# A change to a kernel

A Trainium2 kernel in raw Bass. Each change is traced through the code before it is run; then its result is given, and at the end why.

## The inputs

From the reference program:

~~~python
D_MODEL = 1024
BATCH = 1
SEQ = 256
DEPTH = 1
DEC_BATCH = 1
DEC_SEQ = 64
PAST_LEN = 512
CHUNK = 64
HEAD_DIM = 64
MIX_DIM = D_MODEL
ATT_DIM = MIX_DIM // 2
N_HEADS = ATT_DIM // HEAD_DIM
N_KV_HEADS = max(1, N_HEADS // 4)
Q_PER_KV = N_HEADS // N_KV_HEADS
KV_DIM = N_KV_HEADS * HEAD_DIM
CONV_DIM = MIX_DIM - ATT_DIM
CONV_W = 3
WINDOW = 128
WIN_CHUNKS = WINDOW // CHUNK
IN_DIM = ATT_DIM + 2 * KV_DIM + 3 * CONV_DIM
SPLITS = (ATT_DIM, ATT_DIM + KV_DIM, ATT_DIM + 2 * KV_DIM,
          ATT_DIM + 2 * KV_DIM + CONV_DIM, ATT_DIM + 2 * KV_DIM + 2 * CONV_DIM)
N_EXPERTS = 32
TOP_K = 4
D_FF = D_MODEL
SWIGLU_LIMIT = 7.0
SWIGLU_ALPHA = 1.702
ROW_BLOCK = 128
EPS = 1e-6
NEG = -1e30
kernel_name = 'hybrid_swa_sink_shortconv_moe_stream_step'
_drawn_inputs = setup_inputs
def setup_inputs(seed: int = 0) -> dict:
    key = jax.random.key(seed)
    ks = jax.random.split(key, 19)
    win_cache = min(WINDOW, PAST_LEN)
    def nrm(k, shape, scale=1.0):
        return jax.random.normal(k, shape, jnp.float32) * scale
    return {
        'x_prompt': nrm(ks[0], (BATCH, SEQ, D_MODEL)),
        'x_sample': nrm(ks[1], (DEC_BATCH, DEC_SEQ, D_MODEL)),
        'cache_k': nrm(ks[2], (DEPTH, DEC_BATCH, win_cache, N_KV_HEADS, HEAD_DIM)),
        'cache_v': nrm(ks[3], (DEPTH, DEC_BATCH, win_cache, N_KV_HEADS, HEAD_DIM)),
        'state_conv': nrm(ks[4], (DEPTH, DEC_BATCH, CONV_W - 1, CONV_DIM)),
        'norm1_g': 1.0 + nrm(ks[5], (DEPTH, D_MODEL), 0.1),
        'w_in': nrm(ks[6], (DEPTH, D_MODEL, IN_DIM), D_MODEL ** -0.5),
        'q_norm_g': 1.0 + nrm(ks[7], (DEPTH, HEAD_DIM), 0.1),
        'k_norm_g': 1.0 + nrm(ks[8], (DEPTH, HEAD_DIM), 0.1),
        'sinks': nrm(ks[9], (DEPTH, N_HEADS), 1.0),
        'conv_w': nrm(ks[10], (DEPTH, CONV_W, CONV_DIM), CONV_W ** -0.5),
        'w_out': nrm(ks[11], (DEPTH, MIX_DIM, D_MODEL), MIX_DIM ** -0.5),
        'norm2_g': 1.0 + nrm(ks[12], (DEPTH, D_MODEL), 0.1),
        'w_router': nrm(ks[13], (DEPTH, D_MODEL, N_EXPERTS), D_MODEL ** -0.5),
        'b_router': nrm(ks[14], (DEPTH, N_EXPERTS), 0.01),
        'w_gu': nrm(ks[15], (DEPTH, N_EXPERTS, D_MODEL, 2 * D_FF), D_MODEL ** -0.5),
        'b_gu': nrm(ks[16], (DEPTH, N_EXPERTS, 2 * D_FF), 0.01),
        'w_down': nrm(ks[17], (DEPTH, N_EXPERTS, D_FF, D_MODEL), D_FF ** -0.5),
        'b_down': nrm(ks[18], (DEPTH, N_EXPERTS, D_MODEL), 0.01),
    }
def setup_inputs(seed=0):
    import zlib
    import numpy as np
    out = dict(_drawn_inputs(seed))
    spreads = {}
    factors = {'q_norm_g': 2.719, 'sinks': 8.0, 'b_gu': 8.0, 'b_down': 8.0}
    for name, (base, spread) in spreads.items():
        noise = np.random.default_rng([zlib.crc32(name.encode()), seed]).standard_normal(out[name].shape)
        drawn = base * np.exp(spread * noise) if base else spread * noise
        out[name] = __import__('jax').numpy.asarray(drawn.astype(out[name].dtype))
    for name, factor in factors.items():
        out[name] = (out[name] * factor).astype(out[name].dtype)
    return out
~~~

## The kernel

This version passes the check below. Parts that the changes do not touch are left out, as marked.

~~~python
from contextlib import ExitStack
import concourse.bass as bass
from concourse import mybir
ALU = mybir.AluOpType
ACT = mybir.ActivationFunctionType
AX = mybir.AxisListType
F32 = mybir.dt.float32
F32R = mybir.dt.float32r
I32 = mybir.dt.int32
P = 128
CHUNK = 64
HEAD_DIM = 64
TOP_K = 4
# ... lines 14 to 16 left out
CAP = 64
NO_LOGIT = 3.0e38
def hybrid_layer_kernel(nc, x_prompt, x_sample, cache_k, cache_v, state_conv, norm1_g, w_in, q_norm_g,
# ... lines 20 to 22 left out
    SEQ, D = x_prompt.shape[1:]
    DEC = x_sample.shape[1]
    IN_DIM = w_in.shape[2]
    NH = sinks.shape[1]
# ... lines 27 to 29 left out
    CONV = conv_w.shape[2]
    CW = conv_w.shape[1]
    WIN = cache_k.shape[2]
    NE = w_router.shape[2]
    FF = w_down.shape[2]
    KT = D // P
    FT = FF // P
    CT = CONV // P
    TOK = SEQ + DEC
    NT = 3
    TT = [(0, P), (P, P), (2 * P, DEC)]
    HALF = D // 2
    QT = ATT // P
    NCH = TOK // CHUNK
    SAMPLE = NCH - 1
# ... lines 45 to 48 left out
    FLAT = 2 * FF
# ... lines 50 to 52 left out
    RAW, SPLIT = 8, 4
# ... lines 54 to 57 left out
    with ctx:
        def sb(name, shape, dt=F32):
            return ctx.enter_context(nc.sbuf_tensor(name, shape, dt))
        class Region:
# ... lines 62 to 66 left out
            def put(self, name, *shape, dt=F32, at=None, rows=P):
                size = 4
                for d in shape:
                    size *= d
                at = self.at if at is None else at
                assert at % 32 == 0 and at + size <= self.size, (self.name, name, at + size)
                self.at = at + -(-size // 32) * 32
                return nc.alloc_sbuf_tensor_at(name, [rows, *shape], dt, offset=self.base + at)
        def sem(name):
            return ctx.enter_context(nc.semaphore(name))
        ps = ctx.enter_context(nc.psum_tensor("ps", [P, 8, 512], F32))
        V_G1, V_CONV, V_QG, V_KG = 0, KT, KT + CW * CT, KT + CW * CT + 1
        V_STATE = V_KG + 1
        NV = V_STATE + (CW - 1) * CT
        raw_region = Region("raw_region", (RAW - 1) * FLAT * 4 + (ATT + CONV) // P * TOK * 4)
        raw = raw_region.put("raw", RAW, FLAT)
# ... lines 83 to 85 left out
        split_region = Region("split_region", 2 * SPLIT * FLAT * 4)
        w_hi = split_region.put("w_hi", SPLIT, FLAT, dt=F32R)
# ... lines 88 to 90 left out
        qk_sq = split_region.put("qk_sq", 1 + QT, TOK)
        qT = split_region.put("qT", NCH, NH // NKV, CHUNK)
        kT = split_region.put("kT", TOK)
        w_b = split_region.put("w_b", KT, CONV)
# ... lines 95 to 109 stand in the diff
        ge = work_region.put("ge", FT, CAP, at=work_region.at - FT * 2 * CAP * 4)
        sg = work_region.put("sg", FT, CAP)
        y_hi = work_region.put("y_hi", 2, D, dt=F32R)
# ... lines 113 to 119 left out
        bias_rows = work_region.put("bias_rows", 2 * FF, rows=NE)
        UW = SEQ + DEC + 2 * (CW - 1)
        uT = work_region.put("uT", CT, UW)
        ident = sb("ident", [P, P])
        ones = sb("ones", [P, P])
        before = sb("before", [P, P])
# ... lines 126 to 130 left out
        sink_row = sb("sink_row", [P, NH])
        sink = sb("sink", [P, NH // 2])
        b_rt = sb("b_rt", [P, NE])
        b_guT = sb("b_guT", [P, 2 * FT, NE])
# ... lines 135 to 142 left out
        smx = sb("smx", [P, 8, 4])
        st = sb("st", [P, 4, NT])
        lg = sb("lg", [P, NT, NE])
        top8 = sb("top8", [P, NT, 8])
        top4 = sb("top4", [P, NT, 8])
        left = sb("left", [P, NT, NE])
        sel = sb("sel", [P, NT, NE])
        neg_top = sb("neg_top", [P, NT])
        gates = sb("gates", [P, NT, NE])
        gsum = sb("gsum", [P, NT])
        rank = sb("rank", [P, NT, NE])
        counts = sb("counts", [P, NE], I32)
        most = sb("most", [P, 1])
        most_i = sb("most_i", [P, 1], I32)
        gate_col = sb("gate_col", [P, NT, 2])
# ... lines 158 to 166 stand in the diff
        y_stored = sem("y_stored")
        zeroed, consts, eps_set, heads_set = sem("zeroed"), sem("consts"), sem("eps_set"), sem("heads_set")
        router_set, conv_pad = sem("router_set"), sem("conv_pad")
        x_sumsq, x_std, x_rstd, x_scaled = (sem(n) for n in ("x_sumsq", "x_std", "x_rstd", "x_scaled"))
        vec_turned, vec_ready = sem("vec_turned"), sem("vec_ready")
        bias_turned, bias_ready = sem("bias_turned"), sem("bias_ready")
        x_turned, xnT_ready = sem("x_turned"), sem("xnT_ready")
        qk_done, qk_squared, head_ss, head_std, head_rstd, qk_ready = (sem(n) for n in (
            "qk_done", "qk_squared", "head_ss", "head_std", "head_rstd", "qk_ready"))
        v_done, v_ready = sem("v_done"), sem("v_ready")
        bch_done, c_copied, u_ready, cv_step, conv_mixed = (sem(n) for n in (
            "bch_done", "c_copied", "u_ready", "cv_step", "conv_mixed"))
        sink_set, scores_done, smx_step, smx_neg, exp_done, probs_ready = (sem(n) for n in (
            "sink_set", "scores_done", "smx_step", "smx_neg", "exp_done", "probs_ready"))
        probs_turned, probsT_ready, att_done, att_mixed = (sem(n) for n in (
# ... lines 182 to 187 left out
        route, top_ready, gexp_done, sel_ready, ranked, rank_ready = (sem(n) for n in (
            "route", "top_ready", "gexp_done", "sel_ready", "ranked", "rank_ready"))
        counts_ready = sem("counts_ready")
# ... lines 191 to 202 left out
        B_VEC = 5
# ... lines 204 to 214 left out
        RK = ps[:, 6, 0:(NT + 1) * NE].rearrange("p (t e) -> p t e", t=NT + 1)
# ... lines 216 to 223 left out
        class Chunk:
            def __init__(self, e, c):
                self.e, self.c = e, c
                self.whole = c == CH - 1
                if isinstance(e, int):
                    even, par = e - e % 2, e % 2
                    place = CH * e + c + (DNC if e == 0 else 0) - (GUC if e == NE else 0)
                    assert DNC <= place < LAST
                    self.raw, self.split = place % RAW, place % SPLIT
                    turn = place // RAW
                    self.nth = place - DNC
                    was_whole = lambda ago: place - ago >= CH and (place - ago) % CH == CH - 1
                else:
                    i, par = e
                    self.e = 2 * i + par
                    self.raw, self.split = (CH * par + c) % RAW, (CH * par + c) % SPLIT
                    turn = i * (2 * CH // RAW) + (CH * par + c) // RAW
                    self.nth = i * (2 * CH) + (CH * par + c - DNC)
                    was_whole = lambda ago: (c - ago) % CH == CH - 1
                self.arrivals = turn + 1 - (1 if self.raw < DNC else 0)
                self.reload = isinstance(e, tuple) or self.nth >= RAW
                self.resplit = isinstance(e, tuple) or self.nth >= SPLIT
                self.free_raw = self.nth - RAW + 1
                self.free_split = self.nth - SPLIT + 1 - (SPLIT if was_whole(SPLIT) else 0)
# ... lines 248 to 253 stand in the diff
            def __init__(self, n, e, c):
                self.e, self.raw, self.split = e, c % RAW, c % SPLIT
# ... lines 256 to 264 left out
        def slot(ring, q):
            return ring[:, (q - DNC) % RAW, :]
# ... lines 267 to 289 left out
        def _(sp):
            def load(ch):
                if ch.reload:
                    sp.wait_ge(chunk_used if ch.after_whole else split_done, ch.free_raw)
# ... lines 294 to 298 left out
                sp.dma_start(dst, src).then_inc(raw_in[ch.raw], 16)
            def step_loads(e, which=range(CH)):
                for c in which:
                    ch = Chunk(e, c)
                    if c >= GUC:
                        ch.e = ch.e - 1
                    load(ch)
# ... lines 306 to 314 stand in the diff
                             ).then_inc(wo_in, 16)
            sp.dma_start(w_o[:, QT:MIX, :],
                         w_out[0, ATT:ATT + CONV, :].rearrange("(j p) n -> p j n", p=P)).then_inc(wo_in, 16)
            step_loads(0, range(3))
            sp.wait_ge(bch_done, 3 * CT)
            step_loads(0, range(3, RAW - 1))
            sp.wait_ge(out_done, 2 * NT)
# ... lines 322 to 331 left out
            sp.wait_ge(y_ready, 1)
            sp.dma_start(y_prompt.rearrange("b (t p) d -> p (b t) d", p=P), x[:, 0:2, :]).then_inc(y_stored, 16)
            sp.dma_start(y_sample[0], x[0:DEC, 2, :]).then_inc(y_stored, 16)
            sp.wait_ge(y_stored, 32)
# ... lines 336 to 352 stand in the diff
            pool.affine_select(out=ident[:, :], in_=ident[:, :], compare_op=ALU.not_equal, fill=1.0,
                               base=0, pattern=[[-1, P]], channel_multiplier=1).then_inc(consts, 1)
            pool.affine_select(out=before[:, :], in_=ones[:, :], compare_op=ALU.is_gt, fill=0.0,
                               base=0, pattern=[[1, P]], channel_multiplier=-1).then_inc(consts, 1)
# ... lines 357 to 372 stand in the diff
            pool.dma_start(rows_of(new_v_sample)[roll:WIN, :], v_nat[0:DEC, 2, :]).then_inc(kv_stored, 16)
# ... lines 374 to 379 stand in the diff
            pool.wait_ge(out_done, 2 * NT)
            pool.dma_start(b_dn[:, :], b_down[0]).then_inc(b_down_in, 16)
        @block.tensor
# ... lines 383 to 392 stand in the diff
                for k in range(KT):
# ... lines 394 to 404 stand in the diff
                pe.wait_ge(qk_squared, i + 1)
                if i == 0:
                    pe.wait_ge(heads_set, 5)
                if i < 2:
                    pe.wait_ge(bias_ready, 1)
# ... lines 410 to 413 left out
            for i in range(1 + QT):
                if i == 2:
                    pe.wait_ge(vec_ready, 2)
                for k in range(KT):
# ... lines 418 to 423 stand in the diff
                for k in range(KT):
                    last = mm(ps[0:n, V_BANK, t * P:t * P + KV], xnT[:, k, t0:t0 + n], w_qkv[:, k, ATT + KV:QKV],
                              start=(k == 0), stop=(k == KT - 1))
            last.then_inc(v_done, 1)
            sum_squares(QT)
            def scores(c):
# ... lines 430 to 435 left out
                for b in range(4):
                    g, jp = b // 2, b % 2
                    half = slice(g * HEAD_DIM, (g + 1) * HEAD_DIM)
# ... lines 439 to 452 left out
            def turn_probs(c):
# ... lines 454 to 458 left out
                for b in range(4):
                    for tile, _, k1 in key_tiles(c):
                        last = nc.tensor.transpose(PT[0:k1, tile, b * P:(b + 1) * P],
                                                   probs[:, b, tile * P:tile * P + k1], ident[:, :])
                last.then_inc(probs_turned, 1)
# ... lines 464 to 469 stand in the diff
                for b in range(4):
                    g, jp = b // 2, b % 2
                    cols = slice(g * HEAD_DIM, (g + 1) * HEAD_DIM)
# ... lines 473 to 480 left out
            def turn_keys():
                pe.wait_ge(v_ready, 2)
                nc.tensor.transpose(KO[:, 0, :], kT[:, SEQ - WIN:SEQ], ident[:, :])
                nc.tensor.transpose(KO[0:DEC, 1, :], kT[:, SEQ:TOK], ident[:, :]).then_inc(k_turned, 1)
            for n in range(3 * CT):
# ... lines 486 to 503 left out
                last.then_inc(bch_done, 1)
# ... lines 505 to 513 left out
            pe.wait_ge(u_ready, CT)
            pe.wait_ge(probsT_ready, NCH)
            for s, at in enumerate((SEQ, UW - (CW - 1))):
                for j in range(CT):
                    last = nc.tensor.transpose(ps[0:CW - 1, s, j * P:(j + 1) * P], uT[:, j, at:at + CW - 1],
# ... lines 519 to 530 stand in the diff
                    last.then_inc(out_done, 1)
            def logits(t):
                _, n = TT[t]
# ... lines 534 to 540 stand in the diff
                    out = ps[:, k // 4, (k % 4) * P:(k % 4) * P + n]
                    last = nc.tensor.transpose(out, hn[0:n, t, k * P:(k + 1) * P], ident[0:n, 0:n])
                last.then_inc(hn_turned, 1)
                pe.wait_ge(hnT_ready, t + 1)
                for k in range(KT):
                    last = mm(LG[0:n, t, :], hnT[:, k, 0:n], w_rt[:, k, :], start=(k == 0), stop=(k == KT - 1))
                last.then_inc(logits_done, 1)
# ... lines 548 to 562 stand in the diff
                for k in tiles:
                    for t, (_, m) in enumerate(TT):
                        last = mm(XE[:, k, :], hn[0:m, t, k * P:(k + 1) * P], oh[0:m, t, :, 0, :],
                                  start=(t == 0), stop=(t == NT - 1))
                if KT - 1 in tiles:
                    last.then_inc(gathered, 1)
            def gate_up(chunks, s, between=None):
                for k, ch in enumerate(chunks):
                    pe.wait_ge(split_done, ch.nth + 1)
                    for w in (w_hi, w_lo):
                        for n in range(FLAT // 512):
                            last = mm(GU[:, n, :], xhl[:, s, k, :], w[:, ch.split, n * 512:(n + 1) * 512],
                                      start=(k == 0 and w is w_hi), stop=(k == KT - 1 and w is w_lo),
                                      skip_group_check=True)
                    last.then_inc(chunk_used, 1)
                    if between:
                        between(k)
            def down(n, chunks, between=None):
                pe.wait_ge(he_ready, n + 1)
                for m, ch in enumerate(chunks):
# ... lines 583 to 586 left out
                    for a in range(FPC):
                        for half in range(2):
# ... lines 589 to 594 left out
                            for w in (w_hi, w_lo):
                                last = mm(Y[:, cols], he[:, FPC * m + a, :], w[:, ch.split, w_cols],
                                          start=(m == 0 and a == 0 and w is w_hi),
                                          stop=(m == DNC - 2 and a == FPC - 1 and w is w_lo),
                                          skip_group_check=True)
# ... lines 600 to 620 left out
            def scatter(i, u, experts=(0, 1)):
                t, half = u // 2, u % 2
# ... lines 623 to 677 left out
            def spread_b_down():
                pe.wait_ge(gatesT_ready, 1)
                pe.wait_ge(b_down_in, 16)
                for u in range(2 * NT):
                    t, half = u // 2, u % 2
                    t0, m = t * P, TT[t][1]
                    if u >= 2:
# ... lines 685 to 692 stand in the diff
            even(0, 0, 0)
            spread_b_down()
# ... lines 695 to 720 left out
                    scatter(i, u, (0,))
            further_rounds(pe, again)
# ... lines 723 to 728 stand in the diff
                if t:
                    act.wait_ge(x_sumsq, t)
                A(junk[0:n, :], x[0:n, t, :], ACT.Square, accum_out=st[0:n, 0, t:t + 1]).then_inc(x_sumsq, 1)
# ... lines 732 to 739 stand in the diff
            def root_head(i):
                act.wait_ge(head_ss, i + 1)
                A(qk_sq[:, i, :], ps[:, SS_BANK[i % 2], 0:TOK], ACT.Sqrt, bias=eps[:, :], scale=1.0 / HEAD_DIM
# ... lines 743 to 748 stand in the diff
            nc.scalar.copy(v_nat[:, 0:2, :].rearrange("p t n -> p (t n)"), ps[:, V_BANK, 0:2 * P]).then_inc(v_ready, 1)
            nc.scalar.copy(v_nat[0:DEC, 2, :], ps[0:DEC, V_BANK, 2 * P:3 * P]).then_inc(v_ready, 1)
            root_head(QT)
            def exps(c):
                off, n = key_window(c)
                act.wait_ge(smx_neg, 2 * (c + 1))
                for b in range(4):
                    A(probs[:, b, off:off + n], SC[:, b, off:off + n], ACT.Exp, bias=smx[:, 2, b:b + 1],
                      scale=HEAD_DIM ** -0.5, accum_out=smx[:, 4, b:b + 1]).then_inc(exp_done, 1)
                A(smx[:, 5, :], smx[:, 3, :], ACT.Exp).then_inc(exp_done, 1)
# ... lines 759 to 768 left out
            for n in range(3 * CT):
# ... lines 770 to 779 left out
                elif n == 1:
                    act.wait_ge(k_turned, 1)
                    nc.scalar.copy(k_out[:, 0, :], KO[:, 0, :]).then_inc(k_out_ready, 1)
                    nc.scalar.copy(k_out[0:DEC, 1, :], KO[0:DEC, 1, :]).then_inc(k_out_ready, 1)
            act.wait_ge(u_turned, 1)
            for s in range(2):
                nc.scalar.copy(u_out[:, s, :], ps[0:CW - 1, s, :]).then_inc(u_out_ready, 1)
            def rms_h(t):
                _, n = TT[t]
                act.wait_ge(h_ready, 2 * (t + 1))
                if t:
                    act.wait_ge(h_sumsq, t)
                A(junk_h[0:n, :], x[0:n, t, :], ACT.Square, accum_out=st[0:n, 0, t:t + 1]).then_inc(h_sumsq, 1)
# ... lines 793 to 798 stand in the diff
                if t:
                    act.wait_ge(logits_done, t)
                nc.scalar.copy(hnT[:, :, 0:n], ps[:, 0:2, :].rearrange("p a (k t) -> p (a k) t", t=P)[:, :, 0:n]
                               ).then_inc(hnT_ready, 1)
# ... lines 803 to 821 stand in the diff
                    last = nc.scalar.copy(xhl[:, s, :, 0:CAP], XE[:, :, s * CAP:(s + 1) * CAP])
                last.then_inc(xh_ready, 1)
            def copy_gu(n, last_chunk):
                act.wait_ge(chunk_used, last_chunk.nth + 1)
                nc.scalar.copy(gu_sb[:, :], GU.rearrange("p a n -> p (a n)")).then_inc(gu_copied, 1)
# ... lines 827 to 829 left out
            def split_hh(n):
                act.wait_ge(h_ready2, n + 1)
                nc.scalar.copy(he[:, :, 0:CAP], ue[:, :, :]).then_inc(hh_ready, 1)
            def copy_ohT(i, experts=(0, 1)):
# ... lines 834 to 836 left out
                nc.scalar.copy(gate_row[:, 0:len(experts)], OT[:, 0:len(experts), NT * P]).then_inc(ohT_ready, 1)
# ... lines 838 to 840 left out
            def step(e, at, par, nxt, i=None):
# ... lines 842 to 852 left out
                for c in ahead(par, nxt):
                    split_hi(Chunk(nxt, c))
                    if par and c == 1:
                        split_xh(i + 1)
                if not first:
# ... lines 858 to 870 stand in the diff
            step(1, 1, 1, 2, i=0)
            with act.Fori(1, PAIRS - 1) as i:
# ... lines 873 to 893 left out
        def _(dve):
# ... lines 895 to 897 left out
            for g in range(2):
                half = slice(g * CAP, (g + 1) * CAP)
# ... lines 900 to 902 left out
            for g in range(2):
                half = slice(g * HEAD_DIM, (g + 1) * HEAD_DIM)
# ... lines 905 to 908 left out
            for t, (_, n) in enumerate(TT):
                dve.wait_ge(x_std, t + 1)
                V.reciprocal(st[0:n, 2, t:t + 1], st[0:n, 1, t:t + 1]).then_inc(x_rstd, 1)
# ... lines 912 to 914 left out
            dve.wait_ge(vec_turned, 2)
            V.tensor_copy(vec[:, :], ps[:, B_VEC, 0:NV]).then_inc(vec_ready, 1)
            V.tensor_copy(ckT[:, :], ps[:, B_VEC, P:2 * P]).then_inc(vec_ready, 1)
            dve.wait_ge(vec_ready, 1)
            for t, (t0, n) in enumerate(TT):
                dve.wait_ge(x_turned, t + 1)
                per = KT // len(XT_BANK[t])
                for i, bank in enumerate(XT_BANK[t]):
                    g = vec[:, V_G1 + i * per:V_G1 + (i + 1) * per].unsqueeze(2).to_broadcast([P, per, n])
                    V.tensor_tensor(xnT[:, i * per:(i + 1) * per, t0:t0 + n],
                                    ps[:, bank, 0:per * n].rearrange("p (k t) -> p k t", t=n), g, ALU.mult
# ... lines 926 to 936 stand in the diff
                dve.wait_ge(head_rstd, i + 1)
                if i == 0:
                    V.scalar_tensor_tensor(out=kT[:, :], in0=ps[:, QK_BANK[i], 0:TOK], scalar=vec[:, V_KG:V_KG + 1],
                                           in1=qk_sq[:, i, :], op0=ALU.mult, op1=ALU.mult).then_inc(qk_ready, 1)
                    continue
                for a in range(2):
                    head = 2 * (i - 1) + a
                    g, j = head // (NH // NKV), head % (NH // NKV)
                    src = slice(a * HEAD_DIM, (a + 1) * HEAD_DIM)
                    by_chunk = lambda ap: ap.rearrange("p (c t) -> p c t", t=CHUNK)
                    last = V.scalar_tensor_tensor(
# ... lines 948 to 953 stand in the diff
                dve.wait_ge(scores_done, c + 1)
                if c == 0:
                    dve.wait_ge(sink_set, 2)
                V.tensor_reduce(smx[:, 0, :], SC[:, :, off:off + n], AX.X, ALU.max).then_inc(smx_step, 1)
                dve.wait_ge(smx_step, S + 1)
                V.scalar_tensor_tensor(out=smx[:, 1, :], in0=smx[:, 0, :], scalar=HEAD_DIM ** -0.5, in1=sink[:, :],
                                       op0=ALU.mult, op1=ALU.max).then_inc(smx_step, 1)
                dve.wait_ge(smx_step, S + 2)
                V.tensor_scalar(smx[:, 2, :], smx[:, 1, :], -1.0, None, ALU.mult).then_inc(smx_neg, 1)
                V.tensor_tensor(smx[:, 3, :], sink[:, :], smx[:, 1, :], ALU.subtract).then_inc(smx_neg, 1)
                dve.wait_ge(exp_done, 5 * (c + 1))
                V.tensor_tensor(smx[:, 6, :], smx[:, 4, :], smx[:, 5, :], ALU.add).then_inc(smx_step, 1)
                dve.wait_ge(smx_step, S + 3)
                V.reciprocal(smx[:, 7, :], smx[:, 6, :]).then_inc(smx_step, 1)
# ... lines 968 to 993 left out
            def gate_conv(j):
                dve.wait_ge(bch_done, 3 * j + 3)
# ... lines 996 to 998 left out
                V.tensor_tensor(mixT[:, QT + j, SEQ:TOK], B[:, SEQ:TOK], cv[:, SEQ + CW - 1:], ALU.mult
                                ).then_inc(conv_mixed, 1)
            for n in range(3 * CT):
# ... lines 1002 to 1007 left out
                if n % 2 == 1 and n >= 3:
                    c = (n - 3) // 2
# ... lines 1010 to 1016 stand in the diff
                    V.tensor_tensor(x[0:n, t, cols], ps[0:n, OUT_BANK[t][half], :], x[0:n, t, cols], ALU.add
                                    ).then_inc(h_ready, 1)
                dve.wait_ge(h_std, t + 1)
                V.reciprocal(st[0:n, 2, t:t + 1], st[0:n, 1, t:t + 1]).then_inc(h_rstd, 1)
                dve.wait_ge(h_rstd, t + 1)
                V.scalar_tensor_tensor(out=hn[0:n, t, :], in0=x[0:n, t, :], scalar=st[0:n, 2, t:t + 1],
                                       in1=g2[0:n, :], op0=ALU.mult, op1=ALU.mult).then_inc(hn_ready, 1)
            n_route = [0]
            def then(ins):
# ... lines 1026 to 1059 stand in the diff
                dve.wait_ge(hi_done, ch.nth + 1)
                V.tensor_tensor(w_lo[:, ch.split, :], slot(raw, ch.raw), w_hi[:, ch.split, :], ALU.subtract
                                ).then_inc(split_done, ch.counts)
            def mark_rows(i, e, experts=(0, 1)):
                for s in experts:
                    V.tensor_tensor(oh[:, :, s, :, :], row_ids[:, :].unsqueeze(1).unsqueeze(1).to_broadcast([P, NT, 2, CAP]),
# ... lines 1066 to 1071 stand in the diff
                    last = V.tensor_tensor(xhl[:, s, :, CAP:], XE[:, :, s * CAP:(s + 1) * CAP], xhl[:, s, :, 0:CAP],
                                           ALU.subtract)
                last.then_inc(xl_ready, 1)
            def gate_and_up(n, e):
                bias = lambda f0: b_guT[:, f0:f0 + FT, bass.ds(e, 1)].to_broadcast([P, FT, CAP])
                dve.wait_ge(folded, n + 1)
                V.tensor_tensor(ge[:, :, :], TU[:, 0], bias(0), ALU.add).then_inc(g_biased, 1)
                V.tensor_tensor(ue[:, :, :], TU[:, 1], bias(FT), ALU.add).then_inc(u_biased, 1)
# ... lines 1080 to 1083 left out
            def hidden(n):
                dve.wait_ge(sig_ready, n + 1)
                V.tensor_tensor(ge[:, :, :], ge[:, :, :], sg[:, :, :], ALU.mult).then_inc(gs_ready, 1)
# ... lines 1087 to 1097 left out
            def add_rows(done, told, base, units=range(2 * NT)):
                for u in units:
                    t, half = u // 2, u % 2
                    _, m = TT[t]
# ... lines 1102 to 1105 left out
            def step(e, at, par, nxt, i=None, last=False):
# ... lines 1107 to 1123 left out
                for c in ahead(par, nxt):
                    split_lo(Chunk(nxt, c))
                    if par and c == 1:
# ... lines 1127 to 1138 stand in the diff
                step(2 * i, (i, 0), 0, (i, 1))
                step(2 * i + 1, (i, 1), 1, (i + 1, 0), i=i)
# ... lines 1141 to 1147 left out
            def next_round(q):
                V.tensor_scalar(row_ids[:, :], row_ids[:, :], float(CAP), None, ALU.add).then_inc(round_set, 1)
# ... lines 1150 to 1187 left out
~~~

## The check

Each version is built for the chip and then run in the instruction-level simulator with its race detector on. The run must end, and the outputs must be finite and agree with the reference within bounds. A version can fail by a data race, a semaphore race, a deadlock, NaN or inf, wrong values, a read of memory that it has not written, or a refusal by the build. The simulator fills memory that was never written with NaN and refuses most reads of bytes that still belong to an earlier tile.

## Change 1, to the kernel above

~~~diff
--- before.py
+++ after.py
@@ -95,15 +95,16 @@
         ck_nat = split_region.put("ck_nat", KV)
         cv_nat = split_region.put("cv_nat", KV)
         vec_rows = split_region.put("vec_rows", P, rows=NV)
-        hnT = split_region.put("hnT", KT, P, at=0)
-        g2 = split_region.put("g2", D)
-        w_rt = split_region.put("w_rt", KT, NE)
-        probsT = split_region.put("probsT", 2, 512)
+        probsT = split_region.put("probsT", 2, 512, at=0)
         k_out = split_region.put("k_out", 2, KV)
         c_sb = split_region.put("c_sb", TOK)
-        junk_h = split_region.put("junk_h", D)
         v_nat = split_region.put("v_nat", NT, KV)
         assert split_region.at <= KT * QKV * 4
+        hnT = split_region.put("hnT", KT, P, at=(SPLIT - 1) * FLAT * 4)
+        g2 = split_region.put("g2", D)
+        w_rt = split_region.put("w_rt", KT, NE, at=(2 * SPLIT - 1) * FLAT * 4)
+        junk_h = split_region.put("junk_h", D)
+        sel_sum = split_region.put("sel_sum", NT + 1, NE)
         work_region = Region("work_region", 46144)
         xhl = work_region.put("xhl", 2, KT, 2 * CAP, dt=F32R)
         he = work_region.put("he", FT, 2 * CAP, dt=F32R)
@@ -158,9 +159,8 @@
         gate_row = sb("gate_row", [P, 2])
         x_in = [sem(f"x_in{t}") for t in range(2)]
         wqkv_in, wch_in, wb_in, wo_in = sem("wqkv_in"), sem("wch_in"), sem("wb_in"), sem("wo_in")
-        b_down_in = sem("b_down_in")
-        vec_in, bias_in, cache_in, bcast_in, wrt_in = (sem(n) for n in (
-            "vec_in", "bias_in", "cache_in", "bcast_in", "wrt_in"))
+        b_down_in, sink_in, router_in = sem("b_down_in"), sem("sink_in"), sem("router_in")
+        vec_in, bias_in, ck_in, cv_in = (sem(n) for n in ("vec_in", "bias_in", "ck_in", "cv_in"))
         raw_in = [sem(f"raw_in{q}") for q in range(RAW)]
         hi_done, split_done, chunk_used = sem("hi_done"), sem("split_done"), sem("chunk_used")
         kv_stored = sem("kv_stored")
@@ -248,6 +248,7 @@
                 self.after_whole = was_whole(RAW)
                 self.counts = 2 if was_whole(1) else 1
         AHEAD = [SPLIT - 1, SPLIT]
+        EARLY = SPLIT - 1
         def ahead(par, nxt):
             return range(AHEAD[par]) if nxt != NE else range(GUC, GUC + AHEAD[par] - 1)
         class LateChunk:
@@ -306,9 +307,10 @@
             sp.dma_start(x[:, 0:2, :], x_prompt.rearrange("b (t p) d -> p (b t) d", p=P)).then_inc(x_in[0], 16)
             sp.dma_start(x[0:DEC, 2, :], x_sample[0]).then_inc(x_in[1], 16)
             sp.dma_start(w_qkv[:, :, :], in_dram[:, :, 0:QKV]).then_inc(wqkv_in, 16)
+            sp.wait_ge(bias_in, 16)
+            sp.wait_ge(sink_in, 16)
             sp.dma_start(w_chc[:, :, :], in_dram[:, :, QKV + CONV:IN_DIM]).then_inc(wch_in, 16)
             sp.dma_start(w_b[:, :, :], in_dram[:, :, QKV:QKV + CONV]).then_inc(wb_in, 16)
-            sp.wait_ge(bias_turned, 1)
             for g in range(2):
                 sp.dma_start(w_o[g * HEAD_DIM:(g + 1) * HEAD_DIM, 0:QT, :],
                              w_out[0, g * ATT // 2:(g + 1) * ATT // 2, :].rearrange("(j p) n -> p j n", p=HEAD_DIM)
@@ -336,17 +338,6 @@
             sp.wait_ge(kv_stored, 8 * 16)
         @block.gpsimd
         def _(pool):
-            rows = vec_rows
-            pool.dma_start(rows[V_G1:V_G1 + KT, :], norm1_g.rearrange("l (k p) -> (l k) p", p=P)).then_inc(vec_in, 16)
-            pool.dma_start(rows[V_CONV:V_CONV + CW * CT, :],
-                           conv_w.rearrange("l w (c p) -> (l w c) p", p=P)).then_inc(vec_in, 16)
-            for g in range(2):
-                half = slice(g * HEAD_DIM, (g + 1) * HEAD_DIM)
-                pool.dma_start(rows[V_QG:V_QG + 1, half], q_norm_g).then_inc(vec_in, 16)
-                pool.dma_start(rows[V_KG:V_KG + 1, half], k_norm_g).then_inc(vec_in, 16)
-            pool.dma_start(rows[V_STATE:NV, :],
-                           state_conv.rearrange("l b r (c p) -> (l b r c) p", p=P)).then_inc(vec_in, 16)
-            pool.dma_start(ck_nat[:, :], cache_k[0, 0].rearrange("t h d -> t (h d)")).then_inc(cache_in, 16)
             pool.memset(ident[:, :], 0.0).then_inc(zeroed, 1)
             pool.memset(ones[:, :], 1.0).then_inc(zeroed, 1)
             pool.wait_ge(zeroed, 2)
@@ -357,16 +348,11 @@
             pool.iota(row_ids[:, :], pattern=[[1, CAP]], base=0, channel_multiplier=0,
                       allow_small_or_imprecise_dtypes=True).then_inc(consts, 1)
             pool.dma_start(bias_rows[:, :], b_gu[0]).then_inc(bias_in, 16)
-            pool.dma_start(sink_row[:, :], sinks.to_broadcast([P, NH])).then_inc(bcast_in, 16)
-            pool.dma_start(cv_nat[:, :], cache_v[0, 0].rearrange("t h d -> t (h d)")).then_inc(cache_in, 16)
-            pool.wait_ge(v_done, 1)
-            pool.dma_start(g2[:, :], norm2_g.to_broadcast([P, D])).then_inc(bcast_in, 16)
-            pool.dma_start(b_rt[:, :], b_router.to_broadcast([P, NE])).then_inc(bcast_in, 16)
-            pool.dma_start(w_rt[:, :, :], w_router.rearrange("l (k p) e -> p (l k) e", p=P)).then_inc(wrt_in, 16)
             roll = WIN - DEC
             rows_of = lambda a: a[0, 0].rearrange("t h d -> t (h d)")
-            pool.wait_ge(cache_in, 32)
+            pool.wait_ge(ck_in, 16)
             pool.dma_start(rows_of(new_k_sample)[0:roll, :], ck_nat[DEC:WIN, :]).then_inc(kv_stored, 16)
+            pool.wait_ge(cv_in, 16)
             pool.dma_start(rows_of(new_v_sample)[0:roll, :], cv_nat[DEC:WIN, :]).then_inc(kv_stored, 16)
             pool.wait_ge(v_ready, 2)
             pool.dma_start(rows_of(new_v_prompt), v_nat[:, 1, :]).then_inc(kv_stored, 16)
@@ -374,6 +360,10 @@
             pool.wait_ge(k_out_ready, 2)
             pool.dma_start(rows_of(new_k_prompt), k_out[:, 0, :]).then_inc(kv_stored, 16)
             pool.dma_start(rows_of(new_k_sample)[roll:WIN, :], k_out[0:DEC, 1, :]).then_inc(kv_stored, 16)
+            pool.wait_ge(bch_done, 3 * CT)
+            pool.dma_start(g2[:, :], norm2_g.to_broadcast([P, D])).then_inc(router_in, 16)
+            pool.dma_start(b_rt[:, :], b_router.to_broadcast([P, NE])).then_inc(router_in, 16)
+            pool.dma_start(w_rt[:, :, :], w_router.rearrange("l (k p) e -> p (l k) e", p=P)).then_inc(router_in, 16)
             pool.wait_ge(u_out_ready, 2)
             pool.dma_start(new_conv_prompt[0, 0], u_out[:, 0, :]).then_inc(kv_stored, 16)
             pool.dma_start(new_conv_sample[0, 0], u_out[:, 1, :]).then_inc(kv_stored, 16)
@@ -383,10 +373,6 @@
         def _(pe):
             mm = nc.tensor.matmul
             pe.wait_ge(consts, 3)
-            pe.wait_ge(vec_in, 16 * 7)
-            nc.tensor.transpose(ps[:, B_VEC, 0:NV], vec_rows[:, :], ident[0:NV, 0:NV]).then_inc(vec_turned, 1)
-            pe.wait_ge(cache_in, 32)
-            nc.tensor.transpose(ps[:, B_VEC, P:2 * P], ck_nat[:, :], ident[:, :]).then_inc(vec_turned, 1)
             for t, (_, n) in enumerate(TT):
                 pe.wait_ge(x_scaled, t + 1)
                 per = KT // len(XT_BANK[t])
@@ -394,11 +380,17 @@
                     out = ps[:, XT_BANK[t][k // per], (k % per) * n:(k % per + 1) * n]
                     last = nc.tensor.transpose(out, hn[0:n, t, k * P:(k + 1) * P], ident[0:n, 0:n])
                 last.then_inc(x_turned, 1)
-            pe.wait_ge(bias_in, 16)
-            for f in range(2 * FT):
-                last = nc.tensor.transpose(ps[:, 6, f * NE:(f + 1) * NE], bias_rows[:, f * P:(f + 1) * P],
-                                           ident[0:NE, 0:NE])
-            last.then_inc(bias_turned, 1)
+                if t == 0:
+                    pe.wait_ge(vec_in, 16 * 7)
+                    nc.tensor.transpose(ps[:, B_VEC, 0:NV], vec_rows[:, :], ident[0:NV, 0:NV]).then_inc(vec_turned, 1)
+                    pe.wait_ge(ck_in, 16)
+                    nc.tensor.transpose(ps[:, B_VEC, P:2 * P], ck_nat[:, :], ident[:, :]).then_inc(vec_turned, 1)
+            def turn_biases():
+                pe.wait_ge(bias_in, 16)
+                for f in range(2 * FT):
+                    last = nc.tensor.transpose(ps[:, 6, f * NE:(f + 1) * NE], bias_rows[:, f * P:(f + 1) * P],
+                                               ident[0:NE, 0:NE])
+                last.then_inc(bias_turned, 1)
             pe.wait_ge(xnT_ready, len(TT) + 2)
             pe.wait_ge(wqkv_in, 16)
             def sum_squares(i):
@@ -418,6 +410,8 @@
                     cols = w_qkv[:, k, ATT:ATT + KV] if i == 0 else w_qkv[:, k, (i - 1) * P:i * P]
                     last = mm(ps[:, QK_BANK[i], 0:TOK], cols, xnT[:, k, :], start=(k == 0), stop=(k == KT - 1))
                 last.then_inc(qk_done, 1)
+                if i == 0:
+                    turn_biases()
                 if i >= 1:
                     sum_squares(i - 1)
             for t, (t0, n) in enumerate(TT):
@@ -464,6 +458,8 @@
             def attend(c):
                 pe.wait_ge(probsT_ready, c + 1)
                 pe.wait_ge(v_ready, 2)
+                if c == SAMPLE:
+                    pe.wait_ge(cv_in, 16)
                 if c >= 1:
                     pe.wait_ge(att_mixed, c)
                 parts = key_tiles(c)
@@ -519,12 +515,12 @@
                                                ident[:, :])
             last.then_inc(u_turned, 1)
             pe.wait_ge(wo_in, 48)
-            def project_out(t):
+            def project_out(t, halves=(0, 1)):
                 t0, n = TT[t]
                 if t == 0:
                     pe.wait_ge(att_mixed, NCH)
                     pe.wait_ge(conv_mixed, CT)
-                for half in range(2):
+                for half in halves:
                     for j in range(MIX):
                         last = mm(ps[0:n, OUT_BANK[t][half], :], mixT[:, j, t0:t0 + n],
                                   w_o[:, j, half * HALF:(half + 1) * HALF], start=(j == 0), stop=(j == MIX - 1))
@@ -534,7 +530,7 @@
                 pe.wait_ge(hn_ready, t + 1)
                 if t == 0:
                     pe.wait_ge(u_out_ready, 2)
-                    pe.wait_ge(wrt_in, 16)
+                    pe.wait_ge(router_in, 48)
                 else:
                     pe.wait_ge(hnT_ready, t)
                 for k in range(KT):
@@ -548,15 +544,14 @@
             project_out(0)
             project_out(1)
             logits(0)
-            project_out(2)
+            project_out(2, (0,))
             logits(1)
+            project_out(2, (1,))
             logits(2)
-            pe.wait_ge(sel_ready, 1)
-            for t in range(NT + 1):
-                for s in range(min(t, NT - 1) + 1):
-                    last = mm(RK[:, t, :], before[:, :] if s == t else ones[:, :], sel[:, s, :],
-                              start=(s == 0), stop=(s == min(t, NT - 1)))
-            last.then_inc(ranked, 1)
+            pe.wait_ge(sel_ready, NT)
+            mm(RK[:, :, :], ones[:, :], sel_sum[:, :, :], start=True, stop=False, skip_group_check=True)
+            mm(RK[:, 0:NT, :], before[:, :], sel[:, :, :], start=False, stop=True, skip_group_check=True
+               ).then_inc(ranked, 1)
             def gather(i, tiles=range(KT)):
                 if 0 in tiles:
                     pe.wait_ge(oh_ready, i + 1)
@@ -685,8 +680,8 @@
                         pe.wait_ge(b_added, u - 1)
                     mm(ps[0:m, 6 + half, :], gatesT[:, t0:t0 + m], b_dn[:, half * HALF:(half + 1) * HALF],
                        start=True, stop=True).then_inc(b_spread, 1)
+            gather(0)
             pe.wait_ge(rank_ready, 1)
-            gather(0)
             for t in range(NT):
                 last = nc.tensor.transpose(ps[0:NE, 7, t * P:(t + 1) * P], gates[:, t, :], ident[:, :])
             last.then_inc(gates_turned, 1)
@@ -723,6 +718,19 @@
         @block.scalar
         def _(act):
             A = nc.scalar.activation
+            rows = vec_rows
+            act.dma_start(rows[V_G1:V_G1 + KT, :], norm1_g.rearrange("l (k p) -> (l k) p", p=P)).then_inc(vec_in, 16)
+            act.dma_start(rows[V_CONV:V_CONV + CW * CT, :],
+                           conv_w.rearrange("l w (c p) -> (l w c) p", p=P)).then_inc(vec_in, 16)
+            for g in range(2):
+                half = slice(g * HEAD_DIM, (g + 1) * HEAD_DIM)
+                act.dma_start(rows[V_QG:V_QG + 1, half], q_norm_g).then_inc(vec_in, 16)
+                act.dma_start(rows[V_KG:V_KG + 1, half], k_norm_g).then_inc(vec_in, 16)
+            act.dma_start(rows[V_STATE:NV, :],
+                           state_conv.rearrange("l b r (c p) -> (l b r c) p", p=P)).then_inc(vec_in, 16)
+            act.dma_start(ck_nat[:, :], cache_k[0, 0].rearrange("t h d -> t (h d)")).then_inc(ck_in, 16)
+            act.dma_start(cv_nat[:, :], cache_v[0, 0].rearrange("t h d -> t (h d)")).then_inc(cv_in, 16)
+            act.dma_start(sink_row[:, :], sinks.to_broadcast([P, NH])).then_inc(sink_in, 16)
             act.wait_ge(eps_set, 1)
             for t, (_, n) in enumerate(TT):
                 act.wait_ge(x_in[t // 2], 16)
@@ -732,8 +740,6 @@
                 act.wait_ge(x_sumsq, t + 1)
                 A(st[0:n, 1, t:t + 1], st[0:n, 0, t:t + 1], ACT.Sqrt, bias=eps[0:n, :], scale=1.0 / D
                   ).then_inc(x_std, 1)
-            act.wait_ge(bias_turned, 1)
-            nc.scalar.copy(b_guT[:, :, :].rearrange("p f e -> p (f e)"), ps[:, 6, :]).then_inc(bias_ready, 1)
             def square_head(i):
                 act.wait_ge(qk_done, i + 1)
                 A(qk_sq[:, i, :], ps[:, QK_BANK[i], 0:TOK], ACT.Square).then_inc(qk_squared, 1)
@@ -743,6 +749,9 @@
                   ).then_inc(head_std, 1)
             for i in range(1 + QT):
                 square_head(i)
+                if i == 0:
+                    act.wait_ge(bias_turned, 1)
+                    nc.scalar.copy(b_guT[:, :, :].rearrange("p f e -> p (f e)"), ps[:, 6, :]).then_inc(bias_ready, 1)
                 if i:
                     root_head(i - 1)
             act.wait_ge(v_done, 1)
@@ -793,6 +802,13 @@
                 act.wait_ge(h_sumsq, t + 1)
                 A(st[0:n, 1, t:t + 1], st[0:n, 0, t:t + 1], ACT.Sqrt, bias=eps[0:n, :], scale=1.0 / D
                   ).then_inc(h_std, 1)
+            def split_hi(ch):
+                if ch.whole:
+                    return
+                act.wait_ge(raw_in[ch.raw], 16 * ch.arrivals)
+                if ch.resplit:
+                    act.wait_ge(chunk_used, ch.free_split)
+                nc.scalar.copy(w_hi[:, ch.split, :], slot(raw, ch.raw)).then_inc(hi_done, ch.counts)
             def copy_hnT(t):
                 _, n = TT[t]
                 act.wait_ge(hn_turned, t + 1)
@@ -803,19 +819,17 @@
             rms_h(0)
             rms_h(1)
             copy_hnT(0)
+            act.wait_ge(kv_stored, 8 * 16)
+            act.wait_ge(conv_mixed, CT)
+            act.wait_ge(att_mixed, NCH)
+            for c in range(EARLY):
+                split_hi(Chunk(0, c))
+            copy_hnT(1)
             rms_h(2)
-            copy_hnT(1)
             copy_hnT(2)
             act.wait_ge(top_ready, 1)
             for t in range(NT):
                 A(gates[:, t, :], lg[:, t, :], ACT.Exp, bias=neg_top[:, t:t + 1]).then_inc(gexp_done, 1)
-            def split_hi(ch):
-                if ch.whole:
-                    return
-                act.wait_ge(raw_in[ch.raw], 16 * ch.arrivals)
-                if ch.resplit:
-                    act.wait_ge(chunk_used, ch.free_split)
-                nc.scalar.copy(w_hi[:, ch.split, :], slot(raw, ch.raw)).then_inc(hi_done, ch.counts)
             def split_xh(i, experts=(0, 1)):
                 act.wait_ge(gathered, i + 1)
                 for s in experts:
@@ -858,13 +872,9 @@
                     split_yh(e - 1, 1 - par, Chunk(at, CH - 1))
                 else:
                     act.wait_ge(gates_turned, 1)
+            split_xh(0)
             act.wait_ge(rank_ready, 1)
-            act.wait_ge(kv_stored, 8 * 16)
-            split_hi(Chunk(0, 0))
-            split_hi(Chunk(0, 1))
-            split_xh(0)
-            split_hi(Chunk(0, 2))
-            split_hi(Chunk(0, 3))
+            split_hi(Chunk(0, EARLY))
             act.wait_ge(gates_turned, 1)
             nc.scalar.copy(gatesT[:, :], ps[0:NE, 7, 0:NT * P]).then_inc(gatesT_ready, 1)
             step(0, 0, 0, 1)
@@ -926,11 +936,6 @@
                                     ).then_inc(xnT_ready, 1)
             V.tensor_copy(uT[:, :, SEQ + CW - 1:SEQ + 2 * (CW - 1)],
                           vec[:, V_STATE:NV].rearrange("p (r c) -> p c r", r=CW - 1)).then_inc(conv_pad, 1)
-            dve.wait_ge(bcast_in, 48)
-            for a in range(2):
-                half = slice(a * CHUNK, (a + 1) * CHUNK)
-                V.tensor_copy(sink[half, :], sink_row[half, :].rearrange("p (b a) -> p a b", a=2)[:, a, :]
-                              ).then_inc(sink_set, 1)
             for i in range(1 + QT):
                 dve.wait_ge(head_std, i + 1)
                 V.reciprocal(qk_sq[:, i, :], qk_sq[:, i, :]).then_inc(head_rstd, 1)
@@ -948,6 +953,11 @@
                         out=qT[g * HEAD_DIM:(g + 1) * HEAD_DIM, :, j, :], in0=by_chunk(ps[src, QK_BANK[i], 0:TOK]),
                         scalar=vec[src, V_QG:V_QG + 1], in1=by_chunk(qk_sq[src, i, :]), op0=ALU.mult, op1=ALU.mult)
                 last.then_inc(qk_ready, 1)
+            dve.wait_ge(sink_in, 16)
+            for a in range(2):
+                half = slice(a * CHUNK, (a + 1) * CHUNK)
+                V.tensor_copy(sink[half, :], sink_row[half, :].rearrange("p (b a) -> p a b", a=2)[:, a, :]
+                              ).then_inc(sink_set, 1)
             def softmax(c):
                 off, n = key_window(c)
                 S = 4 * c
@@ -1010,7 +1020,8 @@
                     dve.wait_ge(att_done, c + 1)
                     V.tensor_copy(mixT[:, 0:QT, c * CHUNK:(c + 1) * CHUNK],
                                   AO.rearrange("p (j t) -> p j t", t=CHUNK)).then_inc(att_mixed, 1)
-            for t, (_, n) in enumerate(TT):
+            def norm_h(t):
+                _, n = TT[t]
                 for half in range(2):
                     cols = slice(half * HALF, (half + 1) * HALF)
                     dve.wait_ge(out_done, 2 * t + half + 1)
@@ -1026,34 +1037,19 @@
                 n_route[0] += 1
                 ins.then_inc(route, 1)
                 dve.wait_ge(route, n_route[0])
-            dve.wait_ge(router_set, 2)
-            for t, (_, n) in enumerate(TT):
+            def choose(t):
+                _, n = TT[t]
                 dve.wait_ge(logits_done, t + 1)
                 then(V.tensor_tensor(lg[0:n, t, :], LG[0:n, t, :], b_rt[0:n, :], ALU.add))
                 then(V.max(top8[:, t, :], lg[:, t, :]))
-            then(V.tensor_copy(top4[:, :, 0:TOP_K], top8[:, :, 0:TOP_K]))
-            V.tensor_scalar(neg_top[:, :], top8[:, :, 0], -1.0, None, ALU.mult).then_inc(top_ready, 1)
-            for t in range(NT):
+                then(V.tensor_copy(top4[:, t, 0:TOP_K], top8[:, t, 0:TOP_K]))
+                V.tensor_scalar(neg_top[:, t:t + 1], top8[:, t, 0:1], -1.0, None, ALU.mult).then_inc(top_ready, 1)
                 then(V.match_replace(left[:, t, :], top4[:, t, :], lg[:, t, :], -NO_LOGIT))
-            then(V.tensor_tensor(sel[:, :, :], left[:, :, :], lg[:, :, :], ALU.not_equal))
-            V.memset(sel[DEC:P, 2, :], 0.0).then_inc(sel_ready, 1)
-            dve.wait_ge(sel_ready, 1)
-            dve.wait_ge(gexp_done, NT)
-            then(V.tensor_tensor(gates[:, :, :], gates[:, :, :], sel[:, :, :], ALU.mult))
-            then(V.tensor_reduce(gsum[:, :], gates[:, :, :], AX.X, ALU.add))
-            then(V.memset(gsum[DEC:P, 2:3], 1.0))
-            then(V.reciprocal(gsum[:, :], gsum[:, :]))
-            then(V.tensor_tensor(gates[:, :, :], gates[:, :, :],
-                                 gsum[:, :].unsqueeze(2).to_broadcast([P, NT, NE]), ALU.mult))
-            dve.wait_ge(ranked, 1)
-            then(V.scalar_tensor_tensor(out=rank[:, :, :], in0=RK[:, 0:NT, :], scalar=1.0, in1=sel[:, :, :],
-                                        op0=ALU.add, op1=ALU.mult))
-            then(V.tensor_scalar(rank[:, :, :], rank[:, :, :], -1.0, None, ALU.add))
-            V.tensor_copy(counts[:, :], RK[:, NT, :]).then_inc(counts_ready, 1)
-            then(V.tensor_reduce(most[:, :], RK[:, NT, :], AX.X, ALU.max))
-            V.tensor_copy(most_i[:, :], most[:, :]).then_inc(counts_ready, 1)
-            dve.wait_ge(counts_ready, 2)
-            V.memset(smx[:, 0, 0:1], 0.0).then_inc(rank_ready, 1)
+                then(V.tensor_tensor(sel[:, t, :], left[:, t, :], lg[:, t, :], ALU.not_equal))
+                if n < P:
+                    then(V.memset(sel[n:P, t, :], 0.0))
+                V.tensor_tensor(sel_sum[:, t + 1, :], sel_sum[:, t, :], sel[:, t, :], ALU.add).then_inc(sel_ready, 1)
+                dve.wait_ge(sel_ready, t + 1)
             def split_lo(ch):
                 if ch.whole:
                     return
@@ -1066,6 +1062,34 @@
                                     rank[:, :, bass.ds(e + s, 1)].unsqueeze(3).to_broadcast([P, NT, 2, CAP]),
                                     ALU.is_equal)
                 V.tensor_copy(gate_col[:, :, 0:len(experts)], gates[:, :, bass.ds(e, len(experts))]).then_inc(oh_ready, 1)
+            dve.wait_ge(router_set, 2)
+            dve.wait_ge(router_in, 48)
+            norm_h(0)
+            norm_h(1)
+            then(V.memset(sel_sum[:, 0, :], 0.0))
+            for c in range(EARLY):
+                split_lo(Chunk(0, c))
+            choose(0)
+            choose(1)
+            norm_h(2)
+            choose(2)
+            dve.wait_ge(gexp_done, NT)
+            then(V.tensor_tensor(gates[:, :, :], gates[:, :, :], sel[:, :, :], ALU.mult))
+            then(V.tensor_reduce(gsum[:, :], gates[:, :, :], AX.X, ALU.add))
+            then(V.memset(gsum[DEC:P, 2:3], 1.0))
+            then(V.reciprocal(gsum[:, :], gsum[:, :]))
+            then(V.tensor_tensor(gates[:, :, :], gates[:, :, :],
+                                 gsum[:, :].unsqueeze(2).to_broadcast([P, NT, NE]), ALU.mult))
+            dve.wait_ge(ranked, 1)
+            then(V.scalar_tensor_tensor(out=rank[:, :, :], in0=RK[:, 0:NT, :], scalar=1.0, in1=sel[:, :, :],
+                                        op0=ALU.add, op1=ALU.mult))
+            then(V.tensor_scalar(rank[:, :, :], rank[:, :, :], -1.0, None, ALU.add))
+            mark_rows(0, 0)
+            V.tensor_copy(counts[:, :], RK[:, NT, :]).then_inc(counts_ready, 1)
+            then(V.tensor_reduce(most[:, :], RK[:, NT, :], AX.X, ALU.max))
+            V.tensor_copy(most_i[:, :], most[:, :]).then_inc(counts_ready, 1)
+            dve.wait_ge(counts_ready, 2)
+            V.memset(smx[:, 0, 0:1], 0.0).then_inc(rank_ready, 1)
             def split_xl(i, experts=(0, 1)):
                 dve.wait_ge(xh_ready, i + 1)
                 for s in experts:
@@ -1127,12 +1151,8 @@
                         split_xl(i + 1)
                 if not first:
                     split_yl(e - 1, 1 - par)
-            mark_rows(0, 0)
-            split_lo(Chunk(0, 0))
-            split_lo(Chunk(0, 1))
             split_xl(0)
-            split_lo(Chunk(0, 2))
-            split_lo(Chunk(0, 3))
+            split_lo(Chunk(0, EARLY))
             step(0, 0, 0, 1)
             step(1, 1, 1, 2, i=0)
             with dve.Fori(1, PAIRS - 1) as i:
~~~

### Trace

1. Diff in order.
- Region: `probsT` to offset 0; `hnT`, `g2` to `(SPLIT - 1) * FLAT * 4`; `w_rt`, `junk_h`, new `sel_sum` to `(2 * SPLIT - 1) * FLAT * 4`.
- Semaphores: `bcast_in`, `wrt_in`, `cache_in` give way to `sink_in`, `router_in`, `ck_in`, `cv_in`; new `EARLY = 3`.
- SP: waits `bias_in`, `sink_in` before `w_chc`; drops `bias_turned` before `w_o`.
- Pool: small loads leave; router loads follow `bch_done`.
- PE: vector transposes move after t=0; bias transposes after QK tile 0; `attend` waits `cv_in`; `project_out(2)` is halved; RK becomes two matmuls; `gather(0)` precedes `rank_ready`.
- ACT: issues small loads; bias copy moves; `split_hi` of chunks 0 to 2 comes after `copy_hnT(0)`; `rms_h(2)` comes after `copy_hnT(1)`.
- DVE: sink copy moves; `norm_h(t)` and `choose(t)` replace loops, with `top_ready` and `sel_ready` now per t; `mark_rows(0, 0)` precedes the counts.

2. Space. FLAT = 2048, so a slot is 8192 bytes and the region 65536. `hnT` 24576 to 28672 and `g2` to 32768 fill exactly slot 3 of `w_hi`. `w_rt` 57344 to 58368, `junk_h` to 62464, `sel_sum` (4 x 32 x 4 = 512) to 62976: inside the second half's last slot. Everything fits. The lines for `w_lo`, `w_qkv` and `xnT` are left out.

3. Does an early load of `g2` or `w_rt` hit live phase-one data? `pool.wait_ge(bch_done, 3 * CT)` = 12 places the loads after the last B/C/H matmul, hence after the projection reads of `w_b`. `junk_h` is written after `act.wait_ge(h_ready, 2 * (t + 1))`, downstream of `out_done`, which PE issues after those matmuls. `sel_sum[:, 0, :]` is cleared after two `norm_h` calls. Those are ordered.

4. Do the early splits overwrite live `probsT`, `k_out`, `c_sb` or `v_nat`? ACT first takes `kv_stored` 128 (eight stores of 16), `conv_mixed` CT and `att_mixed` NCH, covering stores, DVE reads and PE reads. DVE's low halves follow `hi_done`. Chunks 0 to 2 use slots `(c + DNC) % 4`; DNC's definition is not printed.

5. Renamed loads. `vec_in`: norm1, conv, four head gains and state make 7, matching `16 * 7`. `router_in`: three loads, 48, waited for by PE and by DVE before `norm_h(0)` reads `g2`. The sink copy waits `sink_in` 16. `cv_nat` is read after `cv_in` by both PE and Pool. Each name has its writer and its wait.

6. The removed `bias_turned` wait on SP also ordered `w_o` and the first three raw loads behind all x transposes, and so behind ACT's `junk` writes. Could `junk` alias their destinations? The placement of `junk` and `w_o` is left out; nothing is concluded.

7. Deadlock? ACT's `copy_hnT(0)` needs PE `logits(0)`, which needs `router_in`; Pool issues that before waiting `u_out_ready`, which ACT has already supplied. DVE's early `split_lo` needs `hi_done` 3, which ACT supplies after `copy_hnT(0)`. PE `logits(1)` needs `hn_ready` 2, available before. `logits(2)` needs `hn_ready` 3, which DVE gives after `choose(1)`, needing only `logits_done` 2. The chain advances.

8. RK. `ones` times `sel_sum` gives for column t the sum over s < t, and for column NT the total; `before` times `sel` adds the within-tile rank over 0:NT. Output is 128 columns of one bank, `start` set once. The old sums are reproduced. PE waits `sel_ready` NT, three increments, after each `sel_sum` write.

9. `top_ready`. Formerly one `V.tensor_scalar(neg_top[:, :], top8[:, :, 0], ...)` incremented it once after all tiles. Now `choose(t)` does `V.tensor_scalar(neg_top[:, t:t + 1], ...).then_inc(top_ready, 1)`, reaching 1, 2, 3. ACT still executes `act.wait_ge(top_ready, 1)`, then for t in 0, 1, 2 `A(gates[:, t, :], lg[:, t, :], ACT.Exp, bias=neg_top[:, t:t + 1])`. Does some other wait cover tiles 1 and 2?

10. Tile 1: before the exps ACT passes `copy_hnT(2)`, which waits `hn_turned` 3. PE gives that after `hn_ready` 3, incremented in `norm_h(2)`, which DVE runs after `choose(1)`. There `neg_top[:, 1:2]` precedes waits on `route` and `sel_ready` in program order. That covers tile 1, at least through DVE's sequence.

11. Tile 2: `choose(2)` starts with `dve.wait_ge(logits_done, 3)`. PE increments that only after `pe.wait_ge(hnT_ready, 3)` and eight matmuls, and `hnT_ready` 3 is the increment on `copy_hnT(2)` itself. So when ACT finishes that copy, `lg[0:n, 2, :]` and `neg_top[:, 2:3]` are still to be written. `top_ready` has stood at 2 since `choose(1)`, so the wait passes at once. ACT runs two 32-element exps, then reads both buffers at t=2. PE meanwhile has eight matmuls, and DVE an add, a max, a copy and the negation, each with a `route` wait. Nothing orders ACT's read against DVE's writes. The engines synchronise only through semaphores, as the Trainium skill's architecture page says. The read is also practically certain to come first, with `neg_top` column 2 holding whatever it held before.

12. Remaining places. `gather(0)` now waits only `oh_ready`, while DVE still reads RK for counts; whether XE shares bank 6 is in left-out lines. The gate transposes into bank 7 stay behind `rank_ready`. `choose(0)` reads LG beside PE's later LG writes; its banks are not printed.

13. Weighing. The unordered read of `lg[:, 2, :]` and `neg_top[:, 2:3]` against `choose(2)` exists on every schedule, and with a threshold of 1 no later line helps. A NaN from an unwritten column would be a consequence of the same access. The forecast is a data race reported by the detector, with an unwritten read or NaN as the nearest alternative name.

Verdict before the run: it fails with a data race (chance of passing: 4 in 100).

### Result

The version read memory that it had not written, or went out of bounds.

~~~text
RuntimeError: Attempt to read data for sbuf tensor neg_top (id: 69) accessed memory that's uninitialized
~~~

## Trying a fix

Steps 9 and 11 found this fault. The message's `neg_top` is the bias of ACT's third exp: `act.wait_ge(top_ready, 1)` asks for one of the three increments that `choose(t)` now gives, so column 2 is read unwritten. The wait must count `NT`; the printed `sel_ready` wait already does.

~~~diff
--- before.py
+++ after.py
@@ -828,5 +828,5 @@
             rms_h(2)
             copy_hnT(2)
-            act.wait_ge(top_ready, 1)
+            act.wait_ge(top_ready, NT)
             for t in range(NT):
                 A(gates[:, t, :], lg[:, t, :], ACT.Exp, bias=neg_top[:, t:t + 1]).then_inc(gexp_done, 1)
~~~

`top_ready` 3 comes from the negation in `choose(2)`, after the `route` waits behind its `lg` write, so all three exps read finished columns. No cycle arises: `choose(2)` needs `logits_done` 3, which needs the `hnT_ready` 3 that ACT gave before this wait. The remaining risk is a fault hidden behind the stopped run, such as `junk` aliasing an earlier load or a bank shared by `gather(0)` and the counts reads; both rest on left-out lines. Chance of passing: 82 in 100.

The patched version passed the check.

The pass confirms that `top_ready` at `NT` cures the fault, in the simulator only (the patched version was not run on a chip). It keeps every part of the change. It gives up a possible overlap: the exps of tiles 0 and 1 also wait for `choose(2)`, where a wait for `t + 1` inside the loop would not hold them. The message names no column, so column 2 rests on steps 10 and 11.

## Why change 1 failed

The deciding rule comes from the message: an uninitialized read like this one, of an activation's bias, stops the run. Before the change, one instruction wrote `neg_top[:, :]` after the three-tile loop and gave the only increment, so a threshold of 1 meant all tiles.

On a chip nothing orders the read: an early one could take tile 2's `lg` and `neg_top` before `choose(2)` writes them. An Exp table load could delay ACT there, so the timing is not certain.

The trace in hindsight. Steps 9 to 11 reached the faulty lines; step 13 ranked the result wrongly. Step 11 expected column 2 to hold "whatever it held before", yet never asked what that was. The only printed write is `neg_top[:, t:t + 1]`, and the message confirms that nothing in the left-out lines had filled the column before the read. Step 13 made this the "nearest alternative name" and put the data race first. The missing order is real, but the read itself stops the run; tracing the column's first write would have given the unwritten read. Step 11 also gave the negation a `route` wait of its own: the add, max and copy go through `then`, while the negation increments `top_ready`.

"Practically certain" was also too strong for a chip: `rms_h(2)` uses Sqrt before these exps, and the Trainium skill's ScalarE page gives about 2.7 µs for a switch to a different set.

Step 12's open points, RK against `gather(0)` and LG beside later writes, stand unchanged in the patched version, which passed the simulator.

To carry over. When one write of a whole tile is split into per-tile writes that each increment the semaphore, recheck every wait's threshold against the new count; then ask whether a part that the wait does not cover has any earlier writer, since that separates an unwritten read from a stale one.
